# A change to a kernel

A Trainium2 kernel in raw Bass. Each change is traced through the code before it is run; then its result is given, and at the end why.

## The inputs

From the reference program:

~~~python
D_MODEL = 1024
BATCH = 1
SEQ = 512
DEPTH = 1
SSM_HEADS = 16
SSM_HEAD_DIM = 64
SSM_WIDTH = SSM_HEADS * SSM_HEAD_DIM
SSM_GROUPS = 2
SSM_STATE = 128
CONV_WIDTH = 4
CHUNK = 128
CONV_DIM = SSM_WIDTH + 2 * SSM_GROUPS * SSM_STATE
ATT_HEADS = 16
ATT_HEAD_DIM = 64
ATT_WIDTH = ATT_HEADS * ATT_HEAD_DIM
Q_BLOCK = 128
MIX_WIDTH = SSM_WIDTH + ATT_WIDTH
D_FF = 4 * D_MODEL
SPLITS = [SSM_WIDTH,
          SSM_WIDTH + CONV_DIM,
          SSM_WIDTH + CONV_DIM + SSM_HEADS,
          SSM_WIDTH + CONV_DIM + SSM_HEADS + ATT_WIDTH,
          SSM_WIDTH + CONV_DIM + SSM_HEADS + 2 * ATT_WIDTH,
          SSM_WIDTH + CONV_DIM + SSM_HEADS + 3 * ATT_WIDTH]
IN_COLS = SPLITS[-1] + ATT_HEADS
DEEPNORM_ALPHA = (2.0 * DEPTH) ** 0.25
DEEPNORM_BETA = (8.0 * DEPTH) ** -0.25
LN_EPS = 1e-5
RMS_EPS = 1e-5
CHUNK_2 = 64
N_PREV_CHUNKS = 8
BAND = N_PREV_CHUNKS + 1
D_MIX = D_MODEL
HEAD_DIM = 64
ATTN_WIDTH = D_MIX // 2
N_ATTN_HEADS = ATTN_WIDTH // HEAD_DIM
CONV_K = 3
def setup_inputs(seed=0):
    out = dict(first_inputs(seed))
    for name, value in second_inputs(seed + 1).items():
        if name != "x":
            out[name + "_2"] = value
    return out
def setup_inputs(seed=0):
    import zlib
    import numpy as np
    out = dict(_drawn_inputs(seed))
    spreads = {}
    factors = {'b_ada': 2.808,
     'conv_b': 8.0,
     'ssm_norm_w': 2.728,
     'ln1_b': 4.015,
     'ln2_b': 4.179,
     'q_norm_g_2': 8.0,
     'k_norm_g_2': 8.0,
     'rel_bias_2': 8.0}
    for name, (base, spread) in spreads.items():
        noise = np.random.default_rng([zlib.crc32(name.encode()), seed]).standard_normal(out[name].shape)
        drawn = base * np.exp(spread * noise) if base else spread * noise
        out[name] = __import__('jax').numpy.asarray(drawn.astype(out[name].dtype))
    for name, factor in factors.items():
        out[name] = (out[name] * factor).astype(out[name].dtype)
    return out
~~~

## The kernel

This version passes the check below. Parts that the changes do not touch are left out, as marked.

~~~python
from contextlib import ExitStack
import numpy as np
import concourse.bass as bass
from concourse import mybir
F32 = mybir.dt.float32
F32R = mybir.dt.float32r
ALU = mybir.AluOpType
ACT = mybir.ActivationFunctionType
AX = mybir.AxisListType.X
P = 128
S = 512
D = 1024
TB = S // P
KT = D // P
SSM_W, SSM_H, HD, ST = 1024, 16, 64, 128
# ... lines 16 to 34 left out
U_XBC = 1
# ... lines 36 to 40 left out
U_WO1 = U_QK1 + 6
U_WO2 = U_WO1 + 4
# ... lines 43 to 45 left out
U_CP = U_QKV2 + 6
U_WO3 = U_CP + 4
U_FF2 = U_WO3 + 4
UNITS = U_FF2 + 8 * QUARTERS
N_ADA, ADA_EARLY = 24, 8
N_LATE = N_ADA - ADA_EARLY
N_XBC = (1, 0)
N_V = (4, 0)
N_WO2 = (5, 1)
# ... lines 55 to 60 left out
P_WO3 = P_FF1 + 2 * QUARTERS + 3
P_FF2 = P_WO3 + 2
T_H, T_SSM, T_ATT, T_X1 = 0, 8, 16, 24
# ... lines 64 to 74 stand in the diff
XS_ORDER = (8, 9, 0, 2, 4, 6, 1, 3, 5, 7)
SSM_BANKS = (0, 1, 2, 3, 4, 5, 0, 1)
ADA_COL = 256
# ... lines 78 to 87 left out
LATE_FIRST = 6
LATE_STEP = (1, 2, 3, 5, 6, 7, 9, 10, 11, 13)
class Link:
    def __init__(self, eng, sem):
        self.eng, self.sem, self.n, self.extra = eng, sem, 0, 0
    def __call__(self, ins):
        self.n += 1
        ins.then_inc(self.sem, 1)
# ... lines 96 to 101 left out
def build(nc, x, c, w_ada, b_ada, w_in, conv_w, conv_b, dt_bias, a_log, d_skip, ssm_norm_w, f_bias,
# ... lines 103 to 105 left out
    with ExitStack() as ctx:
        def sb(name, shape, dt=F32):
            return ctx.enter_context(nc.sbuf_tensor(name, shape, dt))
        def sem(name):
            return ctx.enter_context(nc.semaphore(name))
        bank = [ctx.enter_context(nc.psum_tensor(f"bank{b}", [P, 512], F32)) for b in range(8)]
# ... lines 112 to 117 left out
        a_hi, a_lo = [None] * 2, [None] * 2
        for n in (1, 0):
            a_hi[n], a_lo[n] = sb(f"a_hi{n}", [P, KT, S], F32R), sb(f"a_lo{n}", [P, KT, S], F32R)
        tmp = sb("tmp", [P, 2, S])
# ... lines 122 to 128 left out
        def view(at, *dims):
            n = int(np.prod(dims))
            v = arena[:, at:at + n]
            if len(dims) == 2:
                v = v.rearrange("p (a b) -> p a b", a=dims[0])
            elif len(dims) == 3:
                v = v.rearrange("p (a b c) -> p a b c", a=dims[0], b=dims[1])
            return v
        xtok = view(18432, TB, D)
        ada = view(0, 4, KT, 512)
        xbc = view(4096, CT, S)
        dtf = view(19456, 6, S)
        xs = view(10240, TB, D)
        btok = view(18432, TB, 2, ST)
        xc = view(19456, 1024)
        xd = view(20480, 1024)
        prev = view(21504, 1024)
        cbm = view(16384, 4, 2 * P)
        ada_late = [[view(18432 + 2048 * n, 2048) for n in range(2)], [view(10240 + 2048 * n, 2048) for n in range(2)]]
# ... lines 148 to 154 stand in the diff
        x1 = view(14336, TB, D)
        row = view(18432, 4, D)
        rl = view(0, 2, S)
        qkv2 = view(4096, 3, TB, 512)
        sq2 = view(0, TB, 512)
        qkT2 = view(10240, 2, 4, S)
        cp = view(18432, 8, S)
        relt = view(2048, 2, H2, P)
# ... lines 163 to 169 stand in the diff
        keep = masks[:, 0]
        hide = masks[:, 1]
        poolw = masks
        ones = sb("ones", [P, P])
        vec_in = view(16384, 2, P)
        c_rows = view(16640, P)
        dt_raw = view(16768, KT, DT_W)
# ... lines 177 to 181 left out
        dta = tmp[:, 0].rearrange("p (a b) -> p a b", a=8)
        ex2 = sb("ex", [P, 2, 3, SSM_H])
        st = sb("st", [P, 16])
        head_rs = sb("head_rs", [P, 64])
        st2 = sb("st2", [P, 64])
        stat = sb("stat", [P, 8, 6])
        mv = sb("mv", [P, TB, 2])
        nhalf = sb("nhalf", [P, 64])
# ... lines 190 to 195 stand in the diff
        V_ATT, V_N1, V_N2, V_CW2, V_PS, V_QG, V_KG, V_C = 0, 8, 16, 24, 30, 32, 33, 34
        V_LN = (42, 58)
        mxs, rsum, rinv = sb("mxs", [P, 2, 4]), sb("rsum", [P, 2, 4]), sb("rinv", [P, 2, 4])
        landed = [sem("landed0"), sem("landed1")]
        dt_hi_made, dt_made, x0_lo = sem("dt_hi_made"), sem("dt_made"), sem("x0_lo")
        w_hi_made, w_lo_made, ticks = sem("w_hi_made"), sem("w_lo_made"), sem("ticks")
# ... lines 202 to 204 left out
        tile_made, a_hi_made, a_lo_made = sem("tile_made"), sem("a_hi_made"), sem("a_lo_made")
# ... lines 206 to 213 left out
        late_sum, col_mm, late_made = sem("late_sum"), sem("col_mm"), sem("late_made")
# ... lines 215 to 221 left out
        ex_in, ex_made, xc_made, xd_made = sem("ex_in"), sem("ex_made"), sem("xc_made"), sem("xd_made")
        y_mm, st_mm, prev_made, y_made = sem("y_mm"), sem("st_mm"), sem("prev_made"), sem("y_made")
        y_sq, rs_made = sem("y_sq"), sem("rs_made")
# ... lines 225 to 230 stand in the diff
        cp_read, rrow_mm, rrow_made, r2_made, xhat_made = sem("cp_read"), sem("rrow_mm"), sem("rrow_made"), sem("r2_made"), sem("xhat_made")
        ln_shift, xhat_last = sem("ln_shift"), sem("xhat_last")
        ln_var, ln_rs, ln_made, sum_made = sem("ln_var"), sem("ln_rs"), sem("ln_made"), sem("sum_made")
# ... lines 234 to 253 left out
        def late_place(n):
            at_ = 256 * (n % 2)
            return tmp[:, n // 2 % 2, at_:at_ + 256]
        def late_slot(n):
            return ada_late[n >= LATE_FIRST][n % 2]
# ... lines 259 to 265 left out
            return k_split[:, min(p, 1), half], k_split[:, min(p, 1), 2 + half]
        def own(half):
# ... lines 268 to 273 stand in the diff
        @block.sync
        def _(sp):
            def load(i, per, u0, src, k, split=True):
                if split and not (isinstance(i, int) and i * per + u0 < 3):
                    sp.wait_ge(w_lo_made, at(i, per, u0 - 1))
                sp.dma_start(raw[:, u0 % 2].rearrange("p (k n) -> p k n", k=k), src).then_inc(landed[u0 % 2], 16)
            def columns(i, per, u0, w, col, split=True):
                load(i, per, u0, w[:, :, bass.ds(col, 256)], 8, split)
# ... lines 282 to 286 left out
            def late_ada(n):
                if n < 2:
                    sp.wait_ge(y_mm, 4)
                else:
                    sp.wait_ge(late_sum, n - 1)
                if n in (LATE_FIRST, LATE_FIRST + 1):
                    sp.wait_ge(y_sq, 4)
                    sp.wait_ge(turned, R_SSM + 8)
                col = 256 * (ADA_EARLY + n)
                sp.dma_start(late_slot(n).rearrange("p (k n) -> p k n", k=8), w_ada_v[:, :, col:col + 256])\
                    .then_inc(late_in[n % 2], 16)
# ... lines 298 to 377 left out
        def _(pool):
# ... lines 379 to 480 left out
            pool.tensor_tensor(dt_lo, dt_raw, dt_hi.bitcast(F32), ALU.subtract).then_inc(dt_made, 1)
            for part in range(4):
# ... lines 483 to 485 left out
                ins = pool.tensor_tensor(w_lo[:, U_XBC % 2, cols], raw[:, U_XBC % 2, cols], w_hi[:, U_XBC % 2, cols].bitcast(F32), ALU.subtract)
                ins.then_inc(x0_lo if part < 2 else w_lo_made, 1)
# ... lines 488 to 494 left out
            for u in range(U_QK, U_V + 4):
                lo(u)
                if u == U_V:
                    pool.wait_ge(cum_out, 32)
                    cum_rows(0)
                    cum_rows(1)
            rms_root(0, RMS_EPS)
            for u in range(U_QK1, U_WO1 + 4):
                lo(u)
                if u == U_QK1 + 1:
                    relative()
                if U_QK1 + 1 <= u < U_WO1 + 1:
# ... lines 507 to 512 stand in the diff
            lo(U_WO2 + 2)
            load_row(1, ln1_g)
            load_row(2, ln1_b)
            pool_weights()
            lo(U_WO2 + 3)
            lo(U_WO2 + 4)
# ... lines 519 to 550 left out
        def _(act):
            link = Link(act, act_link)
            def hi(u0, i=0, per=0, late=0):
                act.wait_ge(landed[u0 % 2], at(i, 8 * per, 16 * (u0 // 2 + u0 % 2 + pairs_loaded(u0))))
                if not (isinstance(i, int) and i * per + u0 < 3):
                    act.wait_ge(ticks, at(i, 2 * per, 2 * u0 - 2 + late))
                act.activation(w_hi[:, u0 % 2], raw[:, u0 % 2], ACT.Copy).then_inc(w_hi_made, 1)
            def turned_hi(r0, buf, k, b, scale, bias=None):
                act.wait_ge(turned, r0 + k + 1)
                if bias is None:
                    act.activation(a_hi[buf][:, k], bank[b][:], ACT.Copy, scale=scale).then_inc(a_hi_made, 1)
                else:
                    act.activation(a_hi[buf][:, k], bank[b][:], ACT.Identity, scale=scale, bias=bias).then_inc(a_hi_made, 1)
            def normalize(turn, t):
                act.wait_ge(ln_shift, 3 * turn + t + 1)
                act.activation(x1[:, t], x1[:, t], ACT.Identity, scale=st[:, 8 + t:9 + t], bias=st2[:, 4 + t:5 + t]).then_inc(xhat_made, 1)
            def turned_affine(r0, t0, buf, scale, bias):
                def rest(k):
                    act.wait_ge(a_hi_made, t0 + k + 1)
                    if t0 + k >= 2:
                        act.wait_ge(a_lo_made, t0 + k - 1)
                    act.activation(tmp[:, k % 2], a_hi[buf][:, k].bitcast(F32), ACT.Identity, scale=-1.0, bias=bias(k)).then_inc(tile_made, 1)
# ... lines 573 to 577 left out
            def read_rows(u0, s, dst, scale=None):
                for t in range(TB):
                    act.wait_ge(ticks, 2 * u0 + 3 + t // 2)
                    act.activation(dst(t), bank[4 * s + t][:], ACT.Copy, scale=scale(t) if scale else 1.0).then_inc(evac[s], 1)
            def squares(turn, src, junk, after, n):
                for t in range(TB):
                    act.wait_ge(after, n(t))
                    act.activation(junk, src[:, t], ACT.Square, accum_out=st[:, t:t + 1]).then_inc(y_sq, 1)
# ... lines 586 to 597 stand in the diff
                for m, (b, n) in enumerate(zip(PT_BANKS[h // 16], (4, 4, 2))):
                    act.wait_ge(pt_t, 3 * h + m + 1)
                    act.activation(dst[:, 512 * m:512 * m + n * P], bank[b][:, 0:n * P], ACT.Copy).then_inc(pt_made, 1)
            def feed_forward(u0, m0, n0, i, units):
                for b in range(2):
                    for j in range(4):
                        if j == 2:
                            hi(u0 + 2 * b + 2, i, 8)
                        elif b and j == 0:
                            hi(u0 + 3, i, 8)
                        k = 4 * b + j
                        act.wait_ge(ticks, at(i, 16, 2 * (u0 + 2 * b) + j + 1))
# ... lines 610 to 612 left out
                        act.activation(a_hi[1][:, k], rl[:, k % 2], ACT.Square).then_inc(a_hi_made, 1)
                for b in range(5, units):
                    hi(u0 + b, i, 8)
            def small_vectors():
                act.wait_ge(cleared, 2)
                for at_, src, n, side in ((V_BADA, b_ada, 48, 0), (V_CONVB, conv_b, CT, 0),
# ... lines 619 to 622 left out
                    act.dma_start(vec_in[at_:at_ + n, side, :], src.rearrange("a (k p) -> (a k) p", k=n)).then_inc(vecs_in, 16)
# ... lines 624 to 632 left out
            def g_row(turn, b, place):
                for half in range(2):
                    act.wait_ge(g_mm, 2 * turn + half + 1)
                    act.activation(row[:, place, 512 * half:512 * half + 512], bank[b + half][:], ACT.Copy).then_inc(g_made, 1)
# ... lines 637 to 649 left out
            def copy_xs(m):
                b = XS_ORDER[m]
                act.wait_ge(xs_t, m + 1)
                dst = xs[:, b // 2, 512 * (b % 2):512 * (b % 2) + 512] if b < 8 else \
# ... lines 654 to 710 left out
            def split_hi(n, b):
                pair = n // 2
# ... lines 713 to 738 left out
            def read_v(d):
                act.wait_ge(ticks, 2 * U_V + 2 * d + 2)
                for n in range(2):
                    act.activation(vtok[:, 2 * (d - 2) + n, 512:1024], bank[V_BANKS[d - 2][n]][:], ACT.Copy).then_inc(evac[1], 1)
            read_v(2)
            def wo1_tile(n):
                act.wait_ge(ticks, 2 * U_WO1 + 2 * (n // 2) + 2)
                if n == 0:
                    act.wait_ge(rs_made, 1)
                    act.wait_ge(late_sum, N_LATE)
                t, half = n % 4, n // 4
                act.activation(yacc[:, t, 512 * half:512 * half + 512], bank[n % 2][:], ACT.Copy,
                               scale=st[:, 4 + t:5 + t]).then_inc(yacc_read, 1)
# ... lines 752 to 754 left out
            for s in range(18):
                if s == 2:
                    read_v(3)
                elif 3 <= s < 15:
                    split_hi(s + 1, (s - 1) % 2)
                elif s == 16:
                    wo1_tile(0)
                    wo1_tile(1)
                if s == 1:
                    hi(U_QK1, late=1)
# ... lines 765 to 770 stand in the diff
                if s % 2 == 0 and 2 <= s < 14:
# ... lines 772 to 796 stand in the diff
            for t in range(TB - 1):
                normalize(0, t)
            hi(U_FF1 + 1)
            turned_affine(R_X1, T_X1, 0, lambda k: mod[:, 48 + k:49 + k], lambda k: mod[:, 56 + k:57 + k])
# ... lines 801 to 817 left out
            act.activation(tmp[:, 1], bank[4][:], ACT.Copy).then_inc(rrow_made, 1)
            hi(U_CP + 1)
            act.wait_ge(rel_flip, 1)
            for n in range(2):
                for half in range(2):
                    act.activation(relt[:, 1 - n, 4 * half:4 * half + 4].rearrange("p s k -> p (s k)"), bank[REL_BANKS[n][half]][:], ACT.Copy)\
                        .then_inc(bias_made, 1)
            hi(U_CP + 2)
            for n, band in enumerate((band_q, band_k)):
                act.wait_ge(q2_made, 4 * n + 4)
                for half in range(2):
                    act.dma_start(band[other(half)], qkT2[own(half), n]).then_inc(band_in[n], 16)
# ... lines 830 to 837 stand in the diff
                        b, o = SB[q]
                        return bank[b][:, o:o + (q + 1) * P]
                    probabilities(16 + s - 1, score, prob2[:, (s - 1) % 2])
                if s in (2, 3):
                    mix_hi(s - 2)
                elif s in (6, 7):
# ... lines 844 to 852 stand in the diff
                if k == 4:
                    hi(U_FF2 + 1)
                turned_hi(R_N3, 0, k, N3_BANKS[k], v1[:, V_N2 + k:V_N2 + k + 1])
            squares(3, x1, junk, evac[0], lambda t: 4 * (N_WO3[0] + 1))
# ... lines 857 to 860 left out
        def _(dve):
            link = Link(dve, dve_link)
            def tile_lo(t0, m0, buf, k, i=0, per=0):
                dve.wait_ge(a_hi_made, at(i, per, t0 + 1))
                dve.tensor_tensor(a_lo[buf][:, k], tmp[:, m0 % 2], a_hi[buf][:, k].bitcast(F32), ALU.subtract)\
                    .then_inc(a_lo_made, 1)
            def tmp_free(t0, i=0, per=0):
                if not (isinstance(i, int) and i * per + t0 < 2):
                    dve.wait_ge(a_lo_made, at(i, per, t0 - 1))
            def split_affine(m0, buf, scale):
                for k in range(KT):
                    dve.wait_ge(tile_made, m0 + k + 1)
                    dve.scalar_tensor_tensor(a_lo[buf][:, k], bank[k][:], scale(k), tmp[:, k % 2], ALU.mult, ALU.add).then_inc(a_lo_made, 1)
            def split_turned(t0, buf, scale, banks, k0=0):
                for k in range(len(banks)):
                    dve.wait_ge(a_hi_made, t0 + k + 1)
                    dve.scalar_tensor_tensor(a_lo[buf][:, k0 + k], bank[banks[k]][:], scale(k), a_hi[buf][:, k0 + k].bitcast(F32),
                                             ALU.mult, ALU.subtract).then_inc(a_lo_made, 1)
            def maxima(h, src):
                if h:
                    dve.wait_ge(mx_made, h)
                for q in range(TB):
                    ins = dve.reduce_max(rinv[:, 0, q:q + 1], src(q), AX)
                link(ins)
# ... lines 885 to 898 stand in the diff
                    link(ins)
                    link(dve.bn_aggr(mv[:, t], stat[:, 2 * t:2 * t + 2].rearrange("p a b -> p (a b)")))
                    dve.tensor_scalar(mv[:, t, 1:2], mv[:, t, 1:2], LN_EPS, None, ALU.add).then_inc(ln_var, 1)
            def shift(turn, t):
                dve.wait_ge(ln_rs, 4 * turn + t + 1)
                dve.scalar_tensor_tensor(st2[:, 4 + t:5 + t], mv[:, t, 0:1], -1.0, st[:, 8 + t:9 + t], ALU.mult, ALU.mult).then_inc(ln_shift, 1)
            def normalize_last(turn):
                t = TB - 1
                dve.wait_ge(ln_rs, 4 * turn + TB)
                for half in range(2):
                    part = x1[:, t, 512 * half:512 * half + 512]
                    dve.tensor_scalar(part, part, mv[:, t, 0:1], st[:, 8 + t:9 + t], ALU.subtract, ALU.mult).then_inc(xhat_last, 1)
            def gain(turn):
                dve.wait_ge(turned, (R_X1, R_N2)[turn] + 8)
                dve.wait_ge(rows_in, 32 * turn + 32)
                for t in range(TB):
                    link(dve.tensor_tensor(x1[:, t], x1[:, t], row[:, 1], ALU.mult))
                    dve.tensor_tensor(x1[:, t], x1[:, t], row[:, 2], ALU.add).then_inc(ln_made, 1)
            def wait_row(u0, p0, t, i=0, u_per=0, p_per=0):
                if t % 2 == 0:
                    dve.wait_ge(even_done, at(i, 2 * p_per, 2 * p0 + t // 2 + 1))
                else:
                    dve.wait_ge(ticks, at(i, 2 * u_per, 2 * u0 + 3 + t // 2))
            def feed_forward(u0, t0, m0, n0, p0, i, add):
                for b in range(2):
                    for j in range(4):
# ... lines 925 to 927 left out
                        dve.tensor_tensor(tmp[:, k % 2], rl[:, k % 2], rl[:, k % 2], ALU.mult).then_inc(tile_made, 1)
                        dve.wait_ge(tile_made, at(i, 8, m0 + k + 1))
                        tile_lo(t0 + k, m0 + k, 1, k, i, 8)
                for b in range(2):
                    for t in range(TB):
# ... lines 933 to 953 stand in the diff
                dve.wait_ge(vecs_t, 1)
                dve.tensor_copy(vec[:].rearrange("p a b -> p (a b)"), bank[7][:, 0:256]).then_inc(vecs_made, 1)
                dve.wait_ge(vecs_made, 1)
                for n in range(1, 4):
                    before = [(ada_in[n], 16)] + ([(col_mm, n - 1)] if n >= 2 else [])
                    weigh(tmp[:, n % 2], lambda k: ada[:, n, k], before, ada_sum)
                dve.wait_ge(col_mm, 4)
                dve.tensor_tensor(mod[:, 0:8], bank[7][:, 256:264], v0[:, V_BADA:V_BADA + 8], ALU.add)
                dve.scalar_tensor_tensor(mod[:, 8:16], bank[7][:, 264:272], 1.0, v0[:, V_BADA + 8:V_BADA + 16], ALU.add, ALU.add).then_inc(mod_made, 1)
# ... lines 963 to 967 left out
            def late_mod():
# ... lines 969 to 974 left out
                dve.tensor_tensor(mod[:, 56:64], mod[:, 56:64], mod[:, 24:32], ALU.add).then_inc(late_made, 1)
# ... lines 976 to 1008 left out
            def convolve(n):
                q = XBC_ORDER[n]
                dve.wait_ge(tap_made, n + 1)
                for lag in (1, 2, 3):
                    w = V_CONVW + (3 - lag) * CT + q
                    ins = dve.scalar_tensor_tensor(xbc[:, q, lag:], bank[XBC_BANK[n % 4]][:, 0:S - lag], v0[:, w:w + 1],
# ... lines 1015 to 1033 left out
            def ssd():
# ... lines 1035 to 1056 left out
                for ch in range(TB):
# ... lines 1058 to 1065 left out
                    if ch:
                        for g in range(2):
                            part = slice(512 * g, 512 * g + 512)
                            d = e[:, 0, 8 * g:8 * g + 8].unsqueeze(2).broadcast_to([P, 8, HD])
                            ins = dve.tensor_tensor(by_head(off[:, part]), by_head(bank[2 + g][:]), d, ALU.mult)
# ... lines 1071 to 1090 left out
            def split_lo(n, b):
                for half in range(2):
                    rows_ = own(half)
# ... lines 1094 to 1131 left out
            def pooling(n):
                for n in (n,):
                    u = cp[:, 6 + n]
                    src, at_ = u, 0
                    for lag in (1, 2) if n == 0 else (1, 2, 4, 8):
                        dst = cp[:, at_]
                        link(dve.tensor_copy(dst[:, 0:lag], src[:, 0:lag]))
                        link(dve.tensor_tensor(dst[:, lag:], src[:, lag:], src[:, 0:S - lag], ALU.add))
                        src, at_ = dst, 1 - at_
                    for po, place, w in ((0, at_, 2 if n == 0 else 8), (64, 1 - at_, 4 if n == 0 else 16)):
# ... lines 1142 to 1144 left out
                        ins = dve.scalar_tensor_tensor(u[h, 16:], cp[h, place, 16:], 1.0 / w, u[h, 16:], ALU.mult, ALU.subtract)
# ... lines 1146 to 1168 left out
            dve.wait_ge(a_lo_made, T_H + 8)
# ... lines 1170 to 1180 left out
            for half in range(2):
                split_turned(T_SSM + 4 * half, 1, lambda k: v0[:, V_SSM + 4 * half + k:V_SSM + 4 * half + k + 1],
                             SSM_BANKS[4 * half:4 * half + 4], 4 * half)
                split_lo(2 + half, 6 + half)
            for n in range(LATE_FIRST):
                late_ada(n)
            for s in range(18):
                if 1 <= s < 17:
# ... lines 1189 to 1202 stand in the diff
                ins = dve.tensor_tensor(yacc[:, t], yacc[:, t], row[:, 0], ALU.mult)
            link(ins)
            dve.wait_ge(xre_in, 16)
            for t in range(TB):
                link(dve.scalar_tensor_tensor(yacc[:, t], xre[:, t], ALPHA, yacc[:, t], ALU.mult, ALU.add))
            dve.wait_ge(rs_made, 2)
            dve.wait_ge(g_made, 2)
            for half in range(2):
                for t in range(TB):
                    part = slice(512 * half, 512 * half + 512)
                    wait_row(U_WO2 + 2 * half, P_WO2 + half, t)
# ... lines 1214 to 1217 left out
                    dve.wait_ge(evac[half], 4 * N_WO2[half] + t + 1)
                    dve.tensor_tensor(x1[:, t, part], x1[:, t, part], yacc[:, t, part], ALU.add).then_inc(sum_made, 1)
# ... lines 1220 to 1227 left out
            def accumulate(b, t, part):
                dve.tensor_tensor(yacc[:, t, part], bank[4 * b + t][:], yacc[:, t, part], ALU.add).then_inc(evac[b], 1)
# ... lines 1230 to 1271 left out
            for n in range(2):
                for k in range(4):
                    dve.wait_ge(q2_t, 4 * n + k + 1)
                    dve.tensor_scalar(qkT2[:, n, k], bank[3 + k][:], v1[:, V_QG + n:V_QG + n + 1],
                                      HD ** -0.5 if n == 0 else 1.0, ALU.mult, ALU.mult).then_inc(q2_made, 1)
                if n == 0:
                    read_cp(1)
            for s in range(10):
# ... lines 1280 to 1283 left out
                elif s == 3:
                    mix_lo(0)
                    read_pool(1)
                elif 4 <= s < 8:
                    read_cp(s)
                if s == 4:
                    mix_lo(1)
# ... lines 1291 to 1299 stand in the diff
                    maxima(16 + s, lambda q: bank[SB[q][0]][:, SB[q][1]:SB[q][1] + (q + 1) * P])
                if s < 2:
                    dve.wait_ge(cp_read, s + 1)
                    pooling(s)
# ... lines 1304 to 1310 stand in the diff
                    wait_row(U_WO3 + 2 * half, P_WO3 + half, t)
                    dve.tensor_tensor(part, bank[4 * (1 - half) + t][:], part, ALU.add).then_inc(evac[1 - half], 1)
                split_turned(T_N3 + 4 * half, 0, lambda k: v1[:, V_N2 + 4 * half + k:V_N2 + 4 * half + k + 1], N3_BANKS[4 * half:4 * half + 4], 4 * half)
            def add_scaled(b, t, part):
                dve.scalar_tensor_tensor(x1[:, t, part], bank[4 * b + t][:], st[:, 12 + t:13 + t], x1[:, t, part],
                                         ALU.mult, ALU.add).then_inc(evac[b], 1)
# ... lines 1317 to 1320 left out
        def _(pe):
# ... lines 1322 to 1325 left out
            def column_tile(u0, n, act_buf, dst, t0=None, i=0, per=0):
# ... lines 1327 to 1329 left out
                for k in range(KT):
                    if t0 is not None:
                        pe.wait_ge(a_lo_made, t0 + k + 1)
# ... lines 1333 to 1335 left out
                last.then_inc(ticks, 1)
# ... lines 1337 to 1355 left out
            def row_half(u0, b, s, act_buf, kk0, first, final, wait=None, i=0, per=0):
                slot = (u0 + b) % 2
                pe.wait_ge(w_lo_made, at(i, per, u0 + b + 1))
                order = [(k, t) for k in range(4) for t in range(TB)] if b == 0 else [(k, t) for t in range(TB) for k in range(4)]
                for m, (k, t) in enumerate(order):
                    kk = kk0 + k
                    if wait and t == 0:
                        pe.wait_ge(a_lo_made, wait(kk))
                    a = slice(P * t, P * t + P)
                    w = slice(512 * k, 512 * k + 512)
                    last = three(bank[4 * s + t][:], a_hi[act_buf][:, kk, a], a_lo[act_buf][:, kk, a],
                                 w_hi[:, slot, w], w_lo[:, slot, w], first and k == 0, final and k == 3)
                    if m % 8 == 7:
                        last.then_inc(ticks, 1)
                    elif b == 1 and m % 8 == 3:
                        last.then_inc(even_done, 1)
            def row_pair(u0, s, n_use, act_buf, t0=None, i=0, per=0, uses=0, tstep=0):
                if n_use:
                    pe.wait_ge(evac[s], at(i, 4 * uses, 4 * n_use))
                for b in range(2):
                    wait = None if t0 is None else lambda kk: at(i, tstep, t0 + kk + 1)
                    row_half(u0, b, s, act_buf, 4 * b, b == 0, b == 1, wait, i, per)
# ... lines 1378 to 1396 left out
            def wo1_half(d, b):
                u = U_WO1 + 2 * (d // 2) + b
                pe.wait_ge(w_lo_made, u + 1)
                for n in (2 * d, 2 * d + 1):
# ... lines 1401 to 1405 left out
                    for k in range(4):
                        a, w, kk = slice(P * (n % 4), P * (n % 4) + P), slice(512 * k, 512 * k + 512), 4 * b + k
                        last = three(bank[n % 2][:], a_hi[1][:, kk, a], a_lo[1][:, kk, a],
                                     w_hi[:, u % 2, w], w_lo[:, u % 2, w], kk == 0, kk == KT - 1)
                last.then_inc(ticks, 1)
            def sum_columns(src, b, col, n, signal):
                for h in range(n):
                    last = pe.matmul(bank[b][:, col + h:col + h + 1], src[:, P * h:P * h + P], ones[:, 0:1], start=True, stop=True)
                last.then_inc(signal, 1)
            def late_columns(n):
                pe.wait_ge(late_sum, n + 1)
                sum_columns(late_place(n), 6, ADA_COL + 2 * n, 2, col_mm)
            def turn(src, n=KT, first=0, banks=range(KT)):
                for k in range(first, first + n):
                    for t in range(TB):
                        last = pe.transpose(bank[banks[k]][:, P * t:P * t + P], src[:, t, P * k:P * k + P], ident[:])
                    last.then_inc(turned, 1)
# ... lines 1423 to 1425 left out
            def probs_t(h, src):
                pe.wait_ge(p_made, 4 * h + 4)
                for b in range(10):
                    m, o = b // 4, b % 4
                    if o == 0 and h:
                        pe.wait_ge(pt_made, 3 * (h - 1) + m + 1)
                        if m == 2:
                            pe.wait_ge(o_made, h)
                    last = pe.transpose(bank[PT_BANKS[h // 16][m]][:, o * P:o * P + P], src[:, b * P:b * P + P], ident[:])
                    if b in (3, 7, 9):
# ... lines 1436 to 1446 stand in the diff
                    for k in range(4):
                        m = col + 4 * half + k
                        last = pe.matmul(bank[b + half][:, k * P:k * P + P], mod[:, m:m + 1].broadcast_to([P, P]), ident[:],
                                         start=True, stop=True)
                    last.then_inc(g_mm, 1)
# ... lines 1452 to 1484 left out
            def turn_xs(m):
# ... lines 1486 to 1489 left out
                for k in range(4):
                    if b < 8:
                        src = xbc[:, 4 * (b % 2) + k, P * (b // 2):P * (b // 2) + P]
                    else:
                        t, g = 2 * (b - 8) + k // 2, k % 2
                        src = xbc[:, 8 + g, P * t:P * t + P]
# ... lines 1496 to 1511 left out
            def z_half(d, b):
                u = U_Z + 2 * (d // 2) + b
                pe.wait_ge(w_lo_made, u + 1)
                for n in (2 * d, 2 * d + 1):
                    if b == 0 and d:
                        pe.wait_ge(z_read, n - 1)
                    for k in range(4):
                        a, w, kk = slice(P * (n % 4), P * (n % 4) + P), slice(512 * k, 512 * k + 512), 4 * b + k
# ... lines 1520 to 1570 left out
            def v_half(d, b):
                u = U_V + 2 + b
                pe.wait_ge(w_lo_made, u + 1)
                for n in range(2):
                    for k in range(4):
                        t, w, kk = 2 * (d - 2) + n, slice(512 * k, 512 * k + 512), 4 * b + k
# ... lines 1577 to 1580 left out
            def fox_scores(h):
                pair, half = h // 2, h % 2
# ... lines 1583 to 1587 left out
                for q in range(TB):
                    b, o = SB[q]
                    rows_, n = slice(P * q, P * q + P), (q + 1) * P
# ... lines 1591 to 1613 left out
            for s in range(18):
# ... lines 1615 to 1636 left out
                elif s - 1 in LATE_STEP:
                    late_columns(LATE_FIRST + LATE_STEP.index(s - 1))
                if s < 16:
                    fox_scores(s)
            wo1_half(2, 0)
# ... lines 1642 to 1661 stand in the diff
                    for b in range(2):
                        column_pair(u0 + 2 * b, b, n0[b], 0, t_act if b == 0 else None, i=i, per=8, uses=2)
                    for b in range(2):
                        row_pair(u0 + 4 + 2 * b, b, n0[b] + 1, 1, t0 if b == 0 else None, i=i, per=8, uses=2, tstep=8)
            feed_forward(U_FF1, T_X1, T_HID1, N_FF1)
            turn_blocks(1, N_QKV2)
            pe.wait_ge(a_lo_made, T_N2 + 4)
            row_pair(U_QKV2, 0, N_QKV2[0], 0, T_N2)
            row_pair(U_QKV2 + 2, 1, N_QKV2[1], 0)
# ... lines 1671 to 1678 left out
            def cp_part(n, k0, k1):
# ... lines 1680 to 1688 left out
                if k1 == KT:
                    last.then_inc(ticks, 1)
# ... lines 1691 to 1721 left out
            for s in range(10):
# ... lines 1723 to 1728 left out
                if s == 8:
                    pe.wait_ge(w_lo_made, U_WO3 + 1)
                    pe.wait_ge(a_lo_made, T_MIX + 4)
# ... lines 1732 to 1741 left out
                if s < 8:
# ... lines 1743 to 1750 left out
                    rows_, copied, tile = own(s % 2), other(s % 2), s // 2
                    here = qkT2[rows_, 0, tile], qkT2[rows_, 1, tile]
                    there = (band_q[copied, tile], band_k[copied, tile]) if s else here
                    for q, (q_, k_) in ((1, here), (2, there), (3, here), (0, there)):
                        b, o = SB[q]
                        n = (q + 1) * P
                        last = pe.matmul(bank[b][:, o:o + n], q_[:, P * q:P * q + P], k_[:, 0:n], start=True, stop=True)
# ... lines 1758 to 1768 stand in the diff
            row_half(U_WO3 + 2, 1, 0, 1, 0, False, True)
            pe.wait_ge(a_lo_made, T_N3 + 4)
# ... lines 1771 to 1776 left out
            feed_forward(U_FF2, T_N3, T_HID2, N_FF2)
# ... lines 1778 to 1796 left out
~~~

## The check

Each version is built for the chip and then run in the instruction-level simulator with its race detector on. The run must end, and the outputs must be finite and agree with the reference within bounds. A version can fail by a data race, a semaphore race, a deadlock, NaN or inf, wrong values, a read of memory that it has not written, or a refusal by the build. The simulator fills memory that was never written with NaN and refuses most reads of bytes that still belong to an earlier tile.

## Change 1, to the kernel above

~~~diff
--- before.py
+++ after.py
@@ -64,11 +64,10 @@
 T_HID1 = 32
 T_N2 = T_HID1 + 32
 T_MIX = T_N2 + 8
-T_N3 = T_MIX + 8
+T_N3 = T_MIX + 4
 T_HID2 = T_N3 + 8
 M_H, M_X1, M_HID1, M_N2, M_MIX, M_HID2 = 0, 8, 16, 48, 56, 60
-R_H, R_SSM, R_ATT, R_X1, R_N2, R_ATT2, R_N3 = 0, 8, 16, 24, 32, 40, 44
-ATT_BANKS = (6, 7, 2, 3, 6, 7, 4, 5)
+R_H, R_SSM, R_X1, R_N2, R_N3 = 0, 8, 16, 24, 32
 XS_BANKS = (4, 5)
 XBC_BANK = (1, 2, 3, 0)
 XBC_ORDER = (8, 9, 10, 11, 0, 1, 2, 3, 4, 5, 6, 7)
@@ -148,7 +147,9 @@
         off = view(5120, 1024)
         yacc = view(10240, TB, D)
         vtok = view(0, TB, D)
-        att = view(4096, TB, D)
+        att = view(4096, KT, S)
+        inv_row = view(19712, S)
+        square_sum = view(20224, S)
         prob = view(18432, 1280)
         probT = view(20992, 1280)
         xre = view(0, TB, D)
@@ -163,7 +164,8 @@
         rel_row = view(22272, 256)
         prob2 = view(4096, 2, 1280)
         prob2T = view(6656, 1280)
-        att2 = view(0, TB, 512)
+        inv_row2 = view(0, S)
+        att2 = view(512, 2, S)
         ident = sb("ident", [P, P])
         flip = sb("flip", [P, P])
         masks = sb("masks", [P, 2, P])
@@ -190,6 +192,7 @@
         pinv = sb("pinv", [P, 2, 16])
         acs_d = nc.dram_tensor("acs_d", (16, S), F32).ap()
         ncum_d = nc.dram_tensor("ncum_d", (2, 16, S), F32R).ap()
+        inv_d = nc.dram_tensor("inv_d", (2, S), F32).ap()
         ext_d = nc.dram_tensor("ext_d", (H2, 512), F32).ap()
         v0, v1 = vec[:, 0, :], vec[:, 1, :]
         V_BADA, V_CONVW, V_CONVB, V_SSM = 0, 48, 96, 108
@@ -225,6 +228,9 @@
         cum_in = [sem("cum_in0"), sem("cum_in1")]
         qk_hi, qk_lo, ones_set, zeros_set = sem("qk_hi"), sem("qk_lo"), sem("ones_set"), sem("zeros_set")
         cum_hi = sem("cum_hi")
+        inv_made, inv_out, inv_in = sem("inv_made"), sem("inv_out"), sem("inv_in")
+        band_hi, band_lo = sem("band_hi"), sem("band_lo")
+        square_made, square_added, square_mm = sem("square_made"), sem("square_added"), sem("square_mm")
         s_mm, mx_made, p_made = sem("s_mm"), sem("mx_made"), sem("p_made")
         pt_t, pt_made, o_mm, o_made = sem("pt_t"), sem("pt_made"), sem("o_mm"), sem("o_made")
         rows_in, g_mm, g_made, xre_in, acc0 = sem("rows_in"), sem("g_mm"), sem("g_made"), sem("xre_in"), sem("acc0")
@@ -268,6 +274,15 @@
             return slice(HD * half, HD * half + HD)
         def other(half):
             return slice(HD - HD * half, P - HD * half)
+        def by_query(features, side):
+            return features.rearrange("p (q n) -> p q n", q=TB)[:, (slice(0, 4, 3), slice(1, 3))[side]]
+        def inverse_rows(h, side):
+            rows_ = (inv_row if h < 16 else inv_row2)[own(h % 2)]
+            return rows_.rearrange("p (n q) -> p q n", q=TB)[:, (slice(0, 4, 3), slice(1, 3))[side]]
+        def value_out(side):
+            return bank[3][own(side), 256:512].rearrange("p (q n) -> p q n", q=2)
+        def att_pair(h):
+            return att[:, h // 2] if h < 16 else att2[:, h // 2 % 2]
         band_q, band_k = a_hi[1][:, 0:4].bitcast(F32), a_lo[1][:, 0:4].bitcast(F32)
         dt_hi = a_hi[1][:, 0].rearrange("p (k n) -> p k n", k=KT)
         dt_lo = a_lo[1][:, 0].rearrange("p (k n) -> p k n", k=KT)
@@ -507,6 +522,14 @@
                     cum_rows(u - U_QK1 + 1)
             pool.wait_ge(o_made, 16)
             pool.dma_start(xre, x_v).then_inc(xre_in, 16)
+            for pair in range(1, KT):
+                pool.wait_ge(square_made, pair + 1)
+                if pair == 1:
+                    ins = pool.tensor_tensor(square_sum, tmp[:, 0], tmp[:, 1], ALU.add)
+                else:
+                    pool.wait_ge(square_added, pair - 1)
+                    ins = pool.tensor_tensor(square_sum, square_sum, tmp[:, pair % 2], ALU.add)
+                ins.then_inc(square_added, 1)
             lo(U_WO2)
             lo(U_WO2 + 1)
             rms_root(1, RMS_EPS)
@@ -586,12 +609,32 @@
                     act.wait_ge(y_sq, 4 * turn + t + 1)
             def probabilities(h, src, dst):
                 act.wait_ge(mx_made, h + 1)
-                if h >= 2:
-                    act.wait_ge(o_made, h - 1)
                 for q in range(TB):
                     n = (q + 1) * P
                     act.activation(dst[:, QO[q]:QO[q] + n], src(q), ACT.Exp, bias=mxs[:, h % 2, q:q + 1],
                                    accum_out=rsum[:, h % 2, q:q + 1]).then_inc(p_made, 1)
+            def send_inverse(h):
+                act.wait_ge(inv_made, h + 1)
+                if h >= 2:
+                    act.wait_ge(inv_in, 16 * (h - 1))
+                act.dma_start(inv_d[h % 2:h % 2 + 1].rearrange("a (p q) -> (a p) q", q=TB), rinv[:, 1]).then_inc(inv_out, 16)
+            def fetch_inverse(h):
+                act.wait_ge(inv_out, 16 * (h + 1))
+                if h >= 2:
+                    act.wait_ge(o_made, h - 1)
+                dst = inv_row if h < 16 else inv_row2
+                act.dma_start(dst[own(h % 2)], bass.AP(inv_d.tensor, S * (h % 2), [[0, HD], [1, S]])).then_inc(inv_in, 16)
+            def att_high(pair):
+                if pair == 0:
+                    act.wait_ge(ticks, 2 * U_WO1)
+                act.wait_ge(o_made, 2 * pair + 2)
+                act.activation(a_hi[0][:, pair], att[:, pair], ACT.Copy, scale=v1[:, V_ATT + pair:V_ATT + pair + 1]).then_inc(a_hi_made, 1)
+            def att_square(pair):
+                if pair < 2:
+                    act.wait_ge(col_mm, 4 + N_LATE)
+                else:
+                    act.wait_ge(square_added, max(pair - 2, 1))
+                act.activation(tmp[:, pair % 2], att[:, pair], ACT.Square).then_inc(square_made, 1)
             def copy_probT(h, dst):
                 if h:
                     act.wait_ge(o_mm, h)
@@ -765,6 +808,7 @@
                 elif s == 14:
                     hi(U_WO1 + 1)
                 if s >= 2:
+                    fetch_inverse(s - 2)
                     copy_probT(s - 2, probT)
                 if 1 <= s < 17:
                     probabilities(s - 1, score, prob)
@@ -772,25 +816,40 @@
                     hi(U_QK1 + s // 2)
                 elif s == 17:
                     hi(U_WO1 + 2, late=1)
-            hi(U_WO1 + 3)
+                if 1 <= s < 17:
+                    send_inverse(s - 1)
+                if s == 14:
+                    for pair in range(3):
+                        att_high(pair)
+                elif s == 15:
+                    for pair in range(2):
+                        att_high(3 + pair)
+                        att_square(pair)
+                elif s == 16:
+                    att_high(5)
+                    for pair in (2, 3):
+                        att_square(pair)
             wo1_tile(2)
             wo1_tile(3)
+            hi(U_WO1 + 3)
+            for pair in (4, 5):
+                att_square(pair)
             wo1_tile(4)
             wo1_tile(5)
+            for pair in (6, 7):
+                att_high(pair)
+                att_square(pair)
             g_row(0, 4, 0)
-            for k in range(4):
-                turned_hi(R_ATT, 1, k, ATT_BANKS[k], v1[:, V_ATT + k:V_ATT + k + 1])
             act.wait_ge(ext_out, 32)
-            g_row(1, 4, 3)
+            g_row(1, 6, 3)
+            act.wait_ge(square_mm, 1)
+            act.activation(st[:, 0:4], bank[2][:, 0:4], ACT.Copy).then_inc(y_sq, 4)
             act.wait_ge(ticks, 2 * U_WO1 + 7)
             hi(U_WO2)
             act.wait_ge(ticks, 2 * U_WO1 + 8)
             for n in (6, 7):
                 wo1_tile(n)
-            for k in range(4, KT):
-                turned_hi(R_ATT, 1, k, ATT_BANKS[k], v1[:, V_ATT + k:V_ATT + k + 1])
             hi(U_WO2 + 1)
-            squares(1, att, tmp[:].rearrange("p a b -> p (a b)"), o_made, lambda t: 16)
             hi(U_WO2 + 2)
             hi(U_WO2 + 3)
             hi(U_WO2 + 4)
@@ -830,8 +889,12 @@
             def mix_hi(j):
                 act.wait_ge(tile_made, M_MIX + j + 1)
                 act.activation(a_hi[1][:, MIX_K[j]], tmp[:, 0], ACT.Copy).then_inc(a_hi_made, 1)
+            def band_high(pair):
+                act.wait_ge(o_made, 16 + 2 * pair + 2)
+                act.activation(a_hi[1][:, pair], att2[:, pair % 2], ACT.Copy).then_inc(band_hi, 1)
             for s in range(10):
                 if s >= 2:
+                    fetch_inverse(16 + s - 2)
                     copy_probT(16 + s - 2, prob2T)
                 if 1 <= s < 9:
                     def score(q):
@@ -844,9 +907,12 @@
                     mix_hi(s - 4)
                 if s in (2, 5):
                     hi(U_CP + s // 3 + 3)
+                if 1 <= s < 9:
+                    send_inverse(16 + s - 1)
+                if s in (4, 6, 8):
+                    band_high(s // 2 - 2)
+            band_high(3)
             hi(U_WO3 + 1)
-            for k in range(4):
-                turned_hi(R_ATT2, 1, k, k, 1.0)
             for b in range(1, 4):
                 hi(U_WO3 + b + 1)
             for k in range(KT):
@@ -885,14 +951,24 @@
                 if h >= 2:
                     dve.wait_ge(p_made, 4 * (h - 1))
                 dve.tensor_scalar(mxs[:, h % 2], rinv[:, 0], -1.0, None, ALU.mult).then_inc(mx_made, 1)
-            def output(h, dst):
+            def inverse(h):
                 dve.wait_ge(p_made, 4 * h + 4)
                 if h:
-                    dve.wait_ge(o_made, h)
-                link(dve.reciprocal(rinv[:, 1], rsum[:, h % 2]))
+                    dve.wait_ge(inv_out, 16 * h)
+                dve.reciprocal(rinv[:, 1], rsum[:, h % 2]).then_inc(inv_made, 1)
+            def output(h):
                 dve.wait_ge(o_mm, h + 1)
-                dve.tensor_tensor(dst, bank[3][:, 256:512].rearrange("p (t d) -> p t d", t=TB),
-                                  rinv[:, 1].unsqueeze(2).broadcast_to([P, TB, HD]), ALU.mult).then_inc(o_made, 1)
+                dve.wait_ge(inv_in, 16 * (h + 1))
+                for side in range(2):
+                    last = dve.tensor_tensor(by_query(att_pair(h)[own(h % 2)], side), value_out(side), inverse_rows(h, side), ALU.mult)
+                last.then_inc(o_made, 1)
+            def att_low(pair):
+                dve.wait_ge(a_hi_made, T_ATT + pair + 1)
+                dve.scalar_tensor_tensor(a_lo[0][:, pair], att[:, pair], v1[:, V_ATT + pair:V_ATT + pair + 1],
+                                         a_hi[0][:, pair].bitcast(F32), ALU.mult, ALU.subtract).then_inc(a_lo_made, 1)
+            def band_low(pair):
+                dve.wait_ge(band_hi, pair + 1)
+                dve.tensor_tensor(a_lo[1][:, pair], att2[:, pair % 2], a_hi[1][:, pair].bitcast(F32), ALU.subtract).then_inc(band_lo, 1)
             def half_stats(t, half):
                 ins = dve.bn_stats(stat[:, 2 * t + half], x1[:, t, 512 * half:512 * half + 512])
                 if half:
@@ -933,21 +1009,23 @@
                         wait_row(u0 + 4 + 2 * b, p0 + b, t, i, 8, 2)
                         dve.wait_ge(evac[b], at(i, 8, 4 * (n0[b] + 1) + t))
                         add(b, t, slice(512 * b, 512 * b + 512))
-            def weigh(acc, src, before, signal, middle=None):
+            def weigh(acc, src, before, signal, middle=None, between=None):
                 for wait in before:
                     dve.wait_ge(*wait)
                 link(dve.tensor_scalar(acc, src(0), cact[:, 0:1], None, ALU.mult))
                 for k in range(1, KT):
                     if k == KT // 2 and middle:
                         dve.wait_ge(*middle)
+                    if k == KT // 2 and between is not None:
+                        inverse(between)
                     ins = dve.scalar_tensor_tensor(acc, src(k), cact[:, k:k + 1], acc, ALU.mult, ALU.add)
                     if k < KT - 1:
                         link(ins)
                     else:
                         ins.then_inc(signal, 1)
-            def late_ada(n):
+            def late_ada(n, between=None):
                 before = [(late_in[n % 2], 16 * (n // 2 + 1))] + ([(col_mm, 4 + n - 3)] if n >= 4 else [])
-                weigh(late_place(n), lambda k: late_slot(n)[:, 256 * k:256 * k + 256], before, late_sum)
+                weigh(late_place(n), lambda k: late_slot(n)[:, 256 * k:256 * k + 256], before, late_sum, between=between)
             def start():
                 dve.wait_ge(c_made, 1)
                 weigh(tmp[:, 0], lambda k: ada[:, 0, k], [(ada_half[0], 16)], ada_sum, (ada_half[1], 16))
@@ -1189,14 +1267,24 @@
                     fox_maxima(s - 1)
                 if 3 <= s < 15:
                     split_lo(s + 1, (s - 1) % 2)
-                if s in LATE_STEP:
-                    late_ada(LATE_FIRST + LATE_STEP.index(s))
+                if s == 15:
+                    for pair in range(3):
+                        att_low(pair)
                 elif s == 16:
                     late_mod()
+                if s in LATE_STEP:
+                    late_ada(LATE_FIRST + LATE_STEP.index(s), s - 1)
+                elif 1 <= s < 17:
+                    inverse(s - 1)
+                if s == 16:
+                    att_low(3)
+                    att_low(4)
+                elif s == 17:
+                    att_low(5)
                 if s >= 2:
-                    h = s - 2
-                    output(h, att[:, :, h * HD:h * HD + HD])
-            split_turned(T_ATT, 1, lambda k: v1[:, V_ATT + k:V_ATT + k + 1], ATT_BANKS)
+                    output(s - 2)
+            att_low(6)
+            att_low(7)
             dve.wait_ge(g_made, 2)
             dve.wait_ge(yacc_read, 8)
             for t in range(TB):
@@ -1291,9 +1379,12 @@
                 elif s in (6, 7):
                     gate_conv(s - 6)
                     mix_lo(s - 4)
+                if 1 <= s < 9:
+                    inverse(16 + s - 1)
+                if s in (4, 6, 8):
+                    band_low(s // 2 - 2)
                 if s >= 2:
-                    h = s - 2
-                    output(16 + h, att2[:, :, h * HD:h * HD + HD])
+                    output(16 + s - 2)
                 if s < 8:
                     dve.wait_ge(s_mm, 16 + s + 1)
                     add_relative(s)
@@ -1304,7 +1395,7 @@
                 elif s in (4, 5):
                     dve.wait_ge(cp_read, s + 1)
                     short_conv(s - 4)
-            split_turned(T_MIX + 4, 1, lambda k: 1.0, range(4))
+            band_low(3)
             for half in range(2):
                 for t in range(TB):
                     part = x1[:, t, 512 * half:512 * half + 512]
@@ -1436,11 +1527,17 @@
                         last.then_inc(pt_t, 1)
             def values(h, pT, v):
                 pe.wait_ge(pt_made, 3 * h + 3)
-                for q in range(TB):
-                    for k in range(q + 1):
-                        b = q * (q + 1) // 2 + k
-                        last = pe.matmul(bank[3][:, 256 + q * HD:256 + q * HD + HD], pT[:, b * P:b * P + P], v(k),
-                                         start=k == 0, stop=k == q)
+                blocks = pT.rearrange("p (b n) -> p b n", n=P)
+                for k in range(TB):
+                    if k == 0:
+                        pe.matmul(value_out(0), v(k), blocks[:, 0:7:6], start=True, stop=False)
+                        pe.matmul(value_out(1), v(k), blocks[:, 1:4:2], start=True, stop=False)
+                    else:
+                        last = pe.matmul(value_out(0)[:, 1], v(k), blocks[:, 6 + k], start=False, stop=k == 3)
+                        if k == 1:
+                            pe.matmul(value_out(1), v(k), blocks[:, 2:5:2], start=False, stop=False)
+                        elif k == 2:
+                            pe.matmul(value_out(1)[:, 1], v(k), blocks[:, 5], start=False, stop=True)
                 last.then_inc(o_mm, 1)
             def g_row(col, b):
                 for half in range(2):
@@ -1642,20 +1739,20 @@
             pe.wait_ge(late_made, 1)
             g_row(16, 4)
             wo1_half(2, 1)
+            pe.wait_ge(pt_made, 48)
+            g_row(40, 6)
             wo1_half(3, 0)
-            pe.wait_ge(pt_made, 48)
-            pe.wait_ge(o_made, 16)
-            turn(att, 4, 0, ATT_BANKS)
-            pe.wait_ge(g_made, 2)
-            g_row(40, 4)
+            pe.wait_ge(square_added, 7)
+            for t in range(TB):
+                last = pe.matmul(bank[2][:, t:t + 1], square_sum[:, P * t:P * t + P], ones[:, 0:1], start=True, stop=True)
+            last.then_inc(square_mm, 1)
             wo1_half(3, 1)
             pe.wait_ge(g_made, 4)
-            pe.wait_ge(a_lo_made, T_ATT + 4)
-            turn(att, 4, 4, ATT_BANKS)
+            pe.wait_ge(o_made, 16)
+            pe.wait_ge(y_sq, 8)
             pe.wait_ge(yacc_read, 8)
-            row_pair(U_WO2, 0, N_WO2[0], 1, T_ATT)
-            pe.wait_ge(a_lo_made, T_ATT + 8)
-            row_pair(U_WO2 + 2, 1, N_WO2[1], 1)
+            row_pair(U_WO2, 0, N_WO2[0], 0, T_ATT)
+            row_pair(U_WO2 + 2, 1, N_WO2[1], 0)
             turn_blocks(0, N_FF1)
             def feed_forward(u0, t_act, t0, n0):
                 with pe.Fori(0, QUARTERS) as i:
@@ -1758,11 +1855,9 @@
                     last.then_inc(s_mm, 1)
             mix_rows(1)
             mix_rows(2)
-            pe.wait_ge(pt_made, 3 * 24)
             pe.wait_ge(o_made, 24)
-            turn(att2, 4)
-            row_half(U_WO3, 1, 1, 1, 0, False, True, lambda kk: T_MIX + 4 + kk + 1)
-            pe.wait_ge(a_lo_made, T_MIX + 8)
+            pe.wait_ge(band_lo, 4)
+            row_half(U_WO3, 1, 1, 1, 0, False, True)
             row_half(U_WO3 + 2, 0, 0, 1, 4, True, False)
             pe.wait_ge(evac[1], 4 * N_FF2[1])
             turn(x1, 4, 0, N3_BANKS)
~~~

### Trace

1. Hunks in order.
 - Constants: `T_N3 = T_MIX + 4`; `R_ATT`, `R_ATT2` and `ATT_BANKS` go.
 - Views: `att` becomes [P, 8, 512] at 4096; `inv_row` at 19712; `square_sum` at 20224; `inv_row2` at 0; `att2` at 512.
 - DRAM and semaphores: `inv_d`; `inv_made/out/in`, `band_hi/lo`, `square_made/added/mm`.
 - Helpers: `by_query`, `inverse_rows`, `value_out` (bank 3, columns 256:512), `att_pair`.
 - Pool: a seven-trip loop of square sums, placed after the `xre` DMA.
 - Act: `probabilities` loses its `o_made` wait; `send_inverse`, `fetch_inverse`, `att_high`, `att_square` and `band_high` are placed in the loops; the turned copies and `squares(1, ...)` go.
 - DVE: `output` is split into `inverse` and `output`; `att_low` and `band_low` are added; `weigh` takes `between`.
 - PE: `values` produces transposed outputs; the turns of `att` and `att2` go; bank 2 receives column sums; `g_row(40, 6)`.

2. `values`: block index is q(q+1)/2+k. At k=0, `0:7:6` gives blocks 0 and 6 (q=0, 3), and `1:4:2` gives 1 and 3 (q=1, 2). At k=1: block 7 for q=3, and `2:5:2` gives 2 and 4. At k=2: 8 and 5. At k=3: 9. This covers all ten. Could one start clear another group's bits? Side 0 lies on partitions 0-63 and side 1 on 64-127. The Trainium skill's PSUM page says `first_mm` clears bits per bank and written quadrants, so the two starts touch different quadrants, and each covers both of its query blocks. The sums are sound.

3. Layout of the inverse: `rinv[:, 1]` is [128, 4], written to `inv_d` at p*4+q, and fetched as 512 contiguous values over 64 partitions. `inverse_rows` reads `(n q)` with q selected as {0,3} or {1,2}, the same as `by_query`. Shapes are [64, 2, 128] on all three operands, with one PSUM input and one SBUF input. This agrees.

4. Removed wait in `probabilities`: does anything still protect `rsum[:, h % 2]`? Act issues `send_inverse(h-2)` earlier, and that contains `act.wait_ge(inv_made, h - 1)` in terms of the current h, so reciprocal h-2 has finished. For `prob`, `copy_probT(s-2)` waits for `pt_t` of that head before the overwrite. Both are covered.

5. Inverse traffic: `inverse(h)` waits `inv_out` 16h, so one send is in flight at a time. For `inv_in`, step s=3 issues `fetch_inverse(1)` after `inv_out` 32 with no `o_made` wait, and Act has no `inv_in` wait for fetch 0 ahead of it. `output(0)` waits `inv_in` 16: could the partial counts of fetches 0 and 1 together reach it? The DMA page of the Trainium skill warns that two DMAs in flight on one semaphore can satisfy such a wait early. This is a possible fault, dependent on timing and on how DMA completion is modelled.

6. Space at 19712..20736: `prob` ends at 18432+1280 = 19712 and `probT` starts at 20992, so `inv_row` and `square_sum` fit between them. The first `ada_late` slots reach 22528, but DVE finishes `late_ada(0..5)` before its loop, and fetch 0 needs `inverse(0)` inside it.

7. Split of `att`: `att_high(0)` waits `ticks` 2*U_WO1, the same count that `hi(U_WO1 + 1)` needs at s=14. Pairs 0..2 at s=14 need `o_made` 6; pairs 3, 4 at s=15 need 10; pair 5 at s=16 needs 12. At Act's s=16 the fetches issued run through head 14, so `output` can reach head 14, making `o_made` 15. All those waits can be met. DVE's `att_low` calls at s=15, 16, 17 follow the Act steps that produce their high parts.

8. Squares by hand. At s=15 pairs 0 and 1 take `act.wait_ge(col_mm, 4 + N_LATE)`, which is 20. The final late column is issued by PE at s=14 (`s - 1` = 13), so this resolves. At s=16 the code runs `for pair in (2, 3): att_square(pair)`. Pair 2 takes `act.wait_ge(square_added, max(pair - 2, 1))`, that is, 1.

9. Who raises `square_added` to 1? Only the Pool loop, first trip. In Pool's program order it stands behind `pool.wait_ge(o_made, 16)` and the `xre` DMA, both kept unchanged. Is `o_made` 16 reachable while Act waits at s=16? Each `output(h)` adds one, so 16 needs `output(15)`, called by DVE at s=17.

10. `output(15)` has `dve.wait_ge(inv_in, 16 * (h + 1))`, which is 256, so sixteen fetches. Fetch 15 is `fetch_inverse(s - 2)` at Act's s=17. Also `o_mm` 16 needs `values(15)`, which waits `pt_made` 48 from Act's `copy_probT(15)`, again at s=17. Act cannot enter s=17 before `att_square(2)` at s=16 is released. Could earlier increments of `o_made` replace it? The band heads come later still, and no shown line increments it otherwise.

11. The cycle is closed: Act s=16 waits on Pool's first square sum; Pool waits on `o_made` 16; DVE's `output(15)` waits on Act s=17. No timing choice breaks it, since every edge is a wait or in-order issue on one engine.

12. Remaining places, briefly. `square_mm` waits `square_added` 7 on PE, downstream of the same point. `T_N3 = T_MIX + 4` matches `band_low` signalling `band_lo` instead of `a_lo_made`. `band_high(3)` and `band_low(3)` follow the final band fetch and output, so no comparable cycle is seen there.

13. Ranking: the cycle of step 11 is certain on every schedule. The shared `inv_in` count of step 5 is earlier in program order but only possible. The forecast is a deadlock at Act's s=16 in the first attention loop.

Verdict before the run: it deadlocks (chance of passing: 3 in 100).

### Result

The version deadlocked.

~~~text
DeadlockException: Deadlock detected!
simulate(): machine quiescent with 43 timeline(s) still parked — deadlock:
  core 0 I-1663: parked on SemWait { wait: SyncWait { sync_type: semaphore, id: 186, ant_name: Some("square_added"), wait_mode: sem_ge_imm, wait_value: Some(1), wait_reg: None }, receive_overhead_ns: 8 }
  core 0 I-167: parked on SemWait { wait: SyncWait { sync_type: semaphore, id: 106, ant_name: Some("w_lo_made"), wait_mode: sem_ge_imm, wait_value: Some(26), wait_reg: None }, receive_overhead_ns: 0 }
  core 0 I-3537: parked on SemWait { wait: SyncWait { sync_type: semaphore, id: 193, ant_name: Some("o_mm"), wait_mode: sem_ge_imm, wait_value: Some(16), wait_reg: None }, receive_overhead_ns: 11 }
  core 0 I-585: parked on SemWait { wait: SyncWait { sync_type: semaphore, id: 105, ant_name: Some("w_hi_made"), wait_mode: sem_ge_imm, wait_value: Some(26), wait_reg: None }, receive_overhead_ns: 35 }
[cut]
~~~

## Trying a fix

Steps 8 to 11 found this: `square_added` 1 is `att_square(2)`, `o_mm` 16 is `output(15)`. `w_hi_made` 26 likely puts Pool at a weight split before its square loop, so with Pool's order kept squares 2 and 3 must follow `hi(U_WO1 + 3)`. If step 5's doubt is right, its shared `inv_in` needs serial fetches.

~~~diff
--- before.py
+++ after.py
@@ -620,4 +620,6 @@
                 act.dma_start(inv_d[h % 2:h % 2 + 1].rearrange("a (p q) -> (a p) q", q=TB), rinv[:, 1]).then_inc(inv_out, 16)
             def fetch_inverse(h):
+                if h:
+                    act.wait_ge(inv_in, 16 * h)
                 act.wait_ge(inv_out, 16 * (h + 1))
                 if h >= 2:
@@ -828,10 +830,8 @@
                 elif s == 16:
                     att_high(5)
-                    for pair in (2, 3):
-                        att_square(pair)
             wo1_tile(2)
             wo1_tile(3)
             hi(U_WO1 + 3)
-            for pair in (4, 5):
+            for pair in range(2, 6):
                 att_square(pair)
             wo1_tile(4)
~~~

By `att_square(2)` Act has issued fetch 15, copied head 15 and raised unit `U_WO1 + 3`, so Pool can pass `o_made` 16 and make the first sum. Squares keep their order and counts. Each fetch now follows the `inv_in` increments of earlier fetches, already issued, so no cycle arises there. The risk lies in code no run has reached: the row regions, bank reuse and the band loop, whose printed counts agree. Chance of passing: 77 in 100.

The patched version passed the check.

The run confirms that both deadlock cycles are gone. The patch cures them, and nothing ran on a chip. It gives up squaring pairs 2 and 3 inside step 16. The `inv_in` wait was never tested alone, so the run does not prove that hunk. The try's words that `inv_in` "needs serial fetches" are too strict: one semaphore for each parity of head would also serve, because fetch h+2 already waits for `output(h)` through `o_made`. Placing `w_hi_made` 26 in a weight split was a guess at left-out lines, marked likely.

## Why change 1 failed

The deciding rule is in the code: semaphore waits plus in-order issue on each engine. Before the change Act had no `att_square`, so it waited for no Pool sum inside the attention loop. The `o_made` cycle of step 10 lay behind the stop on the weight split, and the later place of squares 2 and 3 opens both. A chip would hang too (not run), because nothing in the cycle is specific to the checker.

The `inv_in` rule is separate. An increment that a `wait_ge` does not count is safe when it is ordered after that wait or after the increments that it counts. The added wait orders fetch h+1 after fetch h directly, and also covers the wait in `send_inverse`.

The trace in hindsight. The forecast was right, but the Pool edge of its cycle is not the one reported. Steps 8 and 9 decided it: Act's step 16 needs the first Pool square sum.

Step 11 names the edge "Pool waits on `o_made` 16". Pool was parked earlier, likely in `lo(U_WO1 + 2)`, whose high part Act issues at step 17. Step 9 omitted that loop of `lo` calls.

No run reported the `inv_in` race that step 5 feared.

To carry over. When a new wait is added on one engine, list everything queued ahead of its only producer on the other engine, including the weight-splitting calls, and check that none of it needs work the waiting engine issues later.
